# A change to a kernel

A Trainium2 kernel in Tile. Each change is traced through the code before it is run; then its result is given, and at the end why.

## The inputs

From the reference program:

~~~python
D_MODEL = 2048
BATCH = 1
SEQ = 1024
DEPTH = 1
DEC_BATCH = 8
DEC_SEQ = 8
PAST_LEN = 8192
PAGE_SIZE = 128
C_CONV = D_MODEL // 4
CONV_K = 31
DN_HEAD_DIM = 128
DN_HEADS = D_MODEL // 256
DN_WIDTH = DN_HEADS * DN_HEAD_DIM
DN_CONV_K = 4
DN_CHUNK = 64
MEM_HEADS = 4
MEM_HEAD_DIM = D_MODEL // 16
MEM_WIDTH = MEM_HEADS * MEM_HEAD_DIM
MEM_TOKENS = 256
MIX_WIDTH = C_CONV + DN_WIDTH + MEM_WIDTH
IN_SPLIT_SIZES = (C_CONV, C_CONV, C_CONV, 3 * DN_WIDTH, DN_WIDTH, DN_HEADS, DN_HEADS, MEM_WIDTH, MEM_WIDTH)
N_IN = 3 * C_CONV + 4 * DN_WIDTH + 2 * DN_HEADS + 2 * MEM_WIDTH
DEEPNORM_ALPHA = (2 * DEPTH) ** 0.25
DEEPNORM_BETA = (8 * DEPTH) ** -0.25
LN_EPS = 1e-5
NORM_EPS = 1e-6
kernel_name = "hymba_conformer_gdn_memory_step"
_first_inputs = setup_inputs
_narrow_inputs = setup_inputs
~~~

The reference program's inputs, by name, type and shape:

~~~text
x_prompt: float32 [1, 1024, 2048]
x_sample: float32 [8, 8, 2048]
mem_prompt: float32 [1, 256, 2048]
state_conv: float32 [1, 8, 30, 512]
state_qkv_conv: float32 [1, 8, 3, 3072]
state_delta: float32 [1, 8, 8, 128, 128]
cache_mem_k: float32 [1, 8, 256, 4, 128]
cache_mem_v: float32 [1, 8, 256, 4, 128]
w_in: float32 [1, 2048, 6672]
conv_w: float32 [1, 31, 512]
conv_b: float32 [1, 512]
conv_ln_g: float32 [1, 512]
conv_ln_b: float32 [1, 512]
qkv_conv_w: float32 [1, 4, 3072]
a_log: float32 [1, 8]
dt_bias: float32 [1, 8]
delta_norm_w: float32 [1, 128]
w_mem_k: float32 [1, 2048, 512]
w_mem_v: float32 [1, 2048, 512]
w_out: float32 [1, 2048, 2048]
ln_g: float32 [1, 2048]
ln_b: float32 [1, 2048]
~~~

## The kernel

This version passes the check below. Parts that the changes do not touch are left out, as marked.

~~~python
from collections import deque
from contextlib import ExitStack
import concourse.bass as bass
import concourse.tile as tile
from concourse import mybir
from concourse._compat import with_exitstack
F32 = mybir.dt.float32
F32R = mybir.dt.float32r
AF = mybir.ActivationFunctionType
ALU = mybir.AluOpType
AX = mybir.AxisListType
PSUM = bass.MemoryType.PSUM
DRAM = bass.MemoryType.DRAM
P = 128
KT = 16
NH = 8
DEPTH = 1
ALPHA = (2 * DEPTH) ** 0.25
LN_EPS = 1e-5
NORM_EPS = 1e-6
WB = 4
KEEP = 1
NSPLIT = 4 * 2 * 52 + 32 + 8 * KT
QSCALE = 128 ** -0.5
NTOK = (576, 512)
BANKS = (((0, 288), (288, 288)), ((0, 512),))
COL_GLU_A, COL_GLU_B, COL_CGATE = 0, 4, 8
COL_Q, COL_K, COL_V, COL_DGATE = 12, 20, 28, 36
COL_MQ, COL_MGATE = 44, 48
def ct_order():
    order = []
    for h in range(NH):
        order += [COL_K + h, COL_Q + h, COL_V + h, COL_DGATE + h]
    for j in range(4):
        order += [COL_GLU_A + j, COL_GLU_B + j]
    order += [COL_MQ + j for j in range(4)]
    order += [COL_MGATE + j for j in range(4)]
    order += [COL_CGATE + j for j in range(4)]
    return order
class Model:
    def __init__(self):
        self.clk = dict(PE=0.0, ACT=0.0, DVE=0.0, POOL=0.0, SP=0.0, DMA=0.0)
        self.rt = {}
    @staticmethod
    def key(x):
        return getattr(x, "tensor", x).name
    def ready(self, tiles):
        return max([self.rt.get(self.key(t), 0.0) for t in tiles], default=0.0)
    def run(self, eng, cost, out, ins):
        t = max(self.clk[eng], self.ready(ins))
        end = t + cost
        self.clk[eng] = end
        for o in out:
            k = self.key(o)
            self.rt[k] = max(self.rt.get(k, 0.0), end + 170)
def _free(x):
    n = 1
    for d in x.shape[1:]:
        n *= d
    return n
class Proxy:
    def __init__(self, model, name, eng):
        self._m, self._n, self._e = model, name, eng
# ... lines 64 to 96 left out
    def __init__(self, model):
        self.q = []
        self.m = model
    def add(self, g):
        self.q.append([g, ()])
# ... lines 102 to 126 left out
    def drain(self, cond):
        idle = 0
        while cond():
            if self.tick() == 0:
                self.m.clk["PE"] += 200
                idle += 1
                if idle > 5000:
                    raise RuntimeError("side work stuck")
@with_exitstack
def hybrid_step(ctx, tc, I, O):
    nc = tc.nc
    md = Model()
    act, dve, pool, pe, sp = (
        Proxy(md, n, e)
        for n, e in (("ACT", nc.scalar), ("DVE", nc.vector), ("POOL", nc.gpsimd), ("PE", nc.tensor), ("SP", nc.sync))
    )
    xp = ctx.enter_context(tc.tile_pool(name="xp", bufs=1))
    rawp = ctx.enter_context(tc.tile_pool(name="rawp", bufs=5))
    wp = ctx.enter_context(tc.tile_pool(name="wp", bufs=WB))
    psm = ctx.enter_context(tc.tile_pool(name="psm", bufs=4, space=PSUM))
    pss = ctx.enter_context(tc.tile_pool(name="pss", bufs=4, space=PSUM))
    drp = ctx.enter_context(tc.tile_pool(name="drp", bufs=1, space=DRAM))
    sctx = ExitStack()
    cst = sctx.enter_context(tc.tile_pool(name="cst", bufs=1))
    wk = sctx.enter_context(tc.tile_pool(name="wk", bufs=1))
# ... lines 152 to 154 left out
    def nm(s):
        uid[0] += 1
        return f"{s}{uid[0]}"
    wfree = [NW]
    fleet = []
    def W(shape, dt=F32, name="w", held=False):
        if not held:
            wfree[0] -= 1
            assert wfree[0] >= 0, name
        return wk.tile(shape, dt, tag="W", bufs=NW, name=nm(name))
    def T5(shape, dt=F32, name="t"):
        return wk.tile(shape, dt, tag="T5", bufs=N5, name=nm(name))
    def Z(shape, name="z"):
        return wk.tile(shape, F32, tag="Z", bufs=NZ, name=nm(name))
    tfree = [N5 + 4]
    def fr5(n):
        tfree[0] += n
    def room5(n, u):
        while tfree[0] < n + (0 if fleet[0] is u else KEEP):
            yield "B"
        tfree[0] -= n
    def fr(n=1):
        wfree[0] += n
    def room(n, last=None):
        while wfree[0] < n + (0 if last is None or last() else KEEP):
            yield "B"
        wfree[0] -= n
    live = [0]
    freed = [0.0] * 4
    def getps(name="ps"):
        while live[0] >= 4 or min(freed) > md.clk["PE"]:
            yield "B"
        freed.remove(min(freed))
        live[0] += 1
        return pss.tile([P, 512], F32, tag="s", name=nm(name))
    def getps2():
        while live[0] > 2 or sorted(freed)[1] > md.clk["PE"]:
            yield "B"
        out = []
        for _ in range(2):
            out.append((yield from getps()))
        return out
    def relps(n=1):
        live[0] -= n
        freed.extend([max(md.clk["ACT"], md.clk["DVE"]) + 100] * n)
    side = Side(md)
    def need(n=1):
        side.drain(lambda: wfree[0] < n)
    mixd = [drp.tile([KT, P, 1152 - 128 * p], F32, name=f"mx{p}") for p in range(2)]
    written = set()
    order = ct_order()
    def wsrc(ap):
        f = ap.rearrange("p k c -> p (k c)")
        return [("w", f[:, 0:1024], 1024), ("w", f[:, 1024:2048], 1024)]
# ... lines 209 to 230 left out
    XW = 8
    def load_more():
        while nload[0] < len(seq):
# ... lines 234 to 253 left out
            t = rawp.tile([P, 1024], F32, tag="raw", name=nm("raw"))
# ... lines 255 to 262 left out
    def take_x(kind):
        for i, (k, t) in enumerate(loaded):
            if k == kind:
                del loaded[i]
                return t
        raise RuntimeError("x not loaded")
    def done_raw(*last, cnt=outst):
        cnt[0] -= 1
        if cnt is xout:
            fr()
        md.clk["SP"] = max(md.clk["SP"], md.ready(last))
        load_more()
    Y = {}
# ... lines 276 to 278 left out
    def split_quarter():
        if cur[0] is None:
            if not loaded or loaded[0][0] != "w":
                return False
            cur[0] = loaded.popleft()[1]
            cur[1] = 0
# ... lines 285 to 287 left out
        if j < 0 or 8 <= j < 12:
            hi, lo = (wp.tile([P, 512], F32R, tag=x, bufs=WB, name=nm(x)) for x in ("wh", "wl"))
        elif j < 8:
            if j % 2 == 0:
                Y["held"] = Y["p"].tile([P, 2048], F32R, tag="y", bufs=8, name=nm("held"))
            hi, lo = (Y["held"][:, 1024 * (j % 2) + o:1024 * (j % 2) + o + 512] for o in (0, 512))
        else:
            assert nload[0] == len(seq)
            t = rawp.tile([P, 1024], F32R, tag="raw", name=nm("held"))
            hi, lo = t[:, 0:512], t[:, 512:1024]
        act.copy(out=hi, in_=s)
        dve.tensor_tensor(out=lo, in0=s, in1=hi.bitcast(F32), op=ALU.subtract)
        ready.append((hi, lo))
# ... lines 301 to 305 left out
    def ensure(n):
        while len(ready) < n:
            if not split_quarter():
                return
    def cvec(name, shape, src):
        t = cst.tile(shape, F32, name=name)
        sp.dma_start(out=t, in_=src)
        return t
# ... lines 314 to 321 left out
    wbr = cst.tile([P, KT, 32], F32, name="wbr")
    nc.vector.memset(wbr, 0.0)
    ident = cst.tile([P, P], F32, name="ident")
    ones = cst.tile([P, P], F32, name="ones")
    triu = cst.tile([P, P], F32, name="triu")
    tril = cst.tile([P, P], F32, name="tril")
    trilr = cst.tile([P, P], F32R, name="trilr")
    bl8r = cst.tile([P, P], F32R, name="bl8r")
    identr = cst.tile([P, P], F32R, name="identr")
    negr = cst.tile([P, P], F32R, name="negr")
    bu8 = cst.tile([P, P], F32, name="bu8")
    auq = cst.tile([P, P], F32, name="auq")
    LV = (1, 2, 4)
    mlev = {s: cst.tile([P, P], F32, name=f"mlev{s}") for s in LV}
    kab = cst.tile([P, 8], F32, name="kab")
    sgb = cst.tile([P, 8], F32, name="sgb")
    bm4 = cst.tile([P, 4], F32, name="bm4")
    cpm = cst.tile([P, 2], F32, name="cpm")
    kam = cst.tile([P, 1], F32, name="kam")
    sel16 = cst.tile([P, 16], F32, name="sel16")
    x0 = cst.tile([P, 4, 32], F32, name="x0")
    ubuf = [cst.tile([P, 4, P], F32, name=f"ubuf{i}") for i in range(3)]
    rbuf = [cst.tile([64, 4, 64], F32, name=f"rbuf{i}") for i in range(2)]
    powc = cst.tile([P, 8], F32, name="powc")
    nc.gpsimd.memset(ones, 1.0)
    nc.gpsimd.memset(powc[:, 0:4], -0.5)
    nc.gpsimd.memset(powc[:, 4:8], 0.5)
    def sel(out, in_, base, pattern, cm, fill=0.0):
        pool.affine_select(out=out, in_=in_, compare_op=ALU.is_ge, fill=fill, base=base, pattern=pattern,
                           channel_multiplier=cm)
    sel(triu, ones, 0, [[1, P]], -1)
    sel(tril, ones, -1, [[-1, P]], 1)
    sel(ident, triu, 0, [[-1, P]], 1)
    act.copy(out=trilr, in_=tril)
    pool.tensor_copy(out=identr, in_=ident)
    pool.tensor_scalar(out=negr, in0=tril, scalar1=-30000.0, scalar2=0.0, op0=ALU.mult, op1=ALU.add)
    def bat(x):
        return x.rearrange("p (b a t) -> p b a t", a=2, t=8)
    bl8 = W([P, P], name="bl8")
    for a in range(2):
        bu, bw = bat(bu8)[:, :, a, :], bat(bl8)[:, :, a, :]
        sel(bu, bat(ones)[:, :, a, :], 0, [[-16, 8], [0, 8]], 1)
        sel(bu, bu, 0, [[16, 8], [1, 8]], -1)
        sel(bw, bat(ones)[:, :, a, :], -1, [[-16, 8], [-1, 8]], 1)
        sel(bw, bw, 7, [[16, 8], [0, 8]], -1)
    pool.tensor_copy(out=auq, in_=bu8)
    nc.gpsimd.memset(bat(auq)[:, :, 0, :], 0.0)
    pool.tensor_copy(out=bl8r, in_=bl8)
    sel(kab, ones[:, 0:8], 0, [[-16, 8]], 1)
    sel(sgb, kab, 15, [[16, 8]], -1)
    sel(kab, kab, 7, [[16, 8]], -1)
    pool.tensor_tensor(out=sgb, in0=sgb, in1=kab, op=ALU.subtract)
    pool.tensor_tensor(out=sgb, in0=sgb, in1=kab, op=ALU.subtract)
    pool.tensor_tensor(out=bm4, in0=kab[:, 0:4], in1=kab[:, 4:8], op=ALU.add)
    for s in LV:
        nc.gpsimd.memset(mlev[s], 0.0)
        v = mlev[s].rearrange("p (b a u h v) -> p b a u h v", b=8, a=2, h=2, v=s)[:, :, 0, :, 1, :]
        for i in range(4 // s):
            sel(v[:, :, i], bat(ones)[:, :, 0, 0:s], -2 * s * i, [[-16, 8], [0, s]], 1)
            sel(v[:, :, i], v[:, :, i], 2 * s * i + s - 1, [[16, 8], [0, s]], -1)
    xqs = []
    for q in range(4):
        xq = W([P, 32, 16], name="xq")
        nc.gpsimd.memset(xq, 1.0)
        sel(xq, xq, -q, [[1, 32], [32, 16]], -4)
        sel(xq, xq, q, [[-1, 32], [-32, 16]], 4)
        xqs.append(xq)
    dgq = cst.tile([P, 320], F32, name="dgq")
    def skew(x, w):
        y = x.rearrange("p (r x) -> p r x", x=w)[:, :, 0:128]
        return y.rearrange("p r (g y) -> p r g y", y=32)[:, :, :, 0:8]
    for t in ubuf + rbuf + [dgq]:
        nc.gpsimd.memset(t, 0.0)
    nunit = [0]
    mbfree = [1]
    nea = cst.tile([P, NH], F32, name="nea")
    qctx = cst.tile([P, 24, 3], F32, name="qctx")
    qpo = cst.tile([P, 24, 3], F32, name="qpo")
    uctx = cst.tile([P, 4, 30], F32, name="uctx")
    mkd = drp.tile([2, P, 512], F32, name="mkd")
    mem = {}
    Sst = [None] * NH
    def bc(m, n=4):
        return m.unsqueeze(1).to_broadcast([m.shape[0], n, m.shape[1]])
    def bl(z, n, w):
        return z.unsqueeze(2).to_broadcast([z.shape[0], n, w])
    gates = [None, None]
    def gen_gates(p, psl):
        nt = NTOK[p]
        yield from room(1)
        e = W([P, nt], name="bdT", held=True)
        for (o, n), ps in zip(BANKS[p], psl):
            act.copy(out=e[:, o:o + n], in_=ps[:, 0:n])
        lhs = [e[:, 128 * c:128 * c + 128] for c in range(4)]
        if p == 0:
            es = T5([P, P], name="bds")
            src = psl[1][:, 224:288].rearrange("p (b t) -> p b t", t=8).unsqueeze(2).to_broadcast([P, 8, 2, 8])
            act.copy(out=bat(es), in_=src)
            lhs.append(es)
        relps(len(psl))
# ... lines 422 to 425 left out
        fr()
        yield from room(2)
        g0 = W([P, 5, 16], name="g0", held=True)
        if p == 1:
            nc.gpsimd.memset(g0[:, 4, :], 0.0)
        dve.tensor_copy(out=g0[:, 0:len(lhs), :], in_=pst[:, 0:16 * len(lhs)].rearrange("p (c n) -> p c n", n=16))
        relps()
        GT = cst.tile([P, 6, 40], F32, name=f"GT{p}")
        def G(i):
            return GT[:, i, :].rearrange("p (c h) -> p c h", h=NH)
# ... lines 436 to 456 left out
        gh = cst.tile([P, 40], F32R, name=f"gh{p}")
        gl = cst.tile([P, 40], F32, name=f"gl{p}")
        gf = GT[:, 1, :]
        act.copy(out=gh, in_=gf)
        dve.tensor_tensor(out=gl, in0=gf, in1=gh.bitcast(F32), op=ALU.subtract)
        if p == 0:
            gx = T5([P, 8, 8], name="gx")
            dve.tensor_tensor(out=gx, in0=bl(GT[:, 1, 32:40], 8, 8), in1=bc(kab, 8), op=ALU.mult)
        yield (GT, gl) + ((gx,) if p == 0 else ())
        ps = yield from getps()
# ... lines 467 to 474 left out
        if p == 0:
            egs = cst.tile([P, 8, 8], F32, name="egs")
            cs = cst.tile([P, 2, NH], F32, name="cs")
# ... lines 478 to 491 left out
    def transposes(ps, src, n=4, rows=P, cols=P):
        for c in range(n):
            pe.transpose(out=ps[0:cols, c * rows:(c + 1) * rows], in_=src[:, c * cols:(c + 1) * cols],
                         identity=ident[0:rows, 0:rows])
    def rscale(out, srcs, scales):
        for c, (x, s) in enumerate(zip(srcs, scales)):
            act.activation(out=out[:, c, :], in_=x, func=AF.Identity, scale=s)
    def g3(ps, n=4, w=P):
        return ps[:, 0:n * w].rearrange("p (c n) -> p c n", c=n)
    def put_mixed(p, k, m):
        yield (m,)
        yield from room(1)
        hi = W([P, NTOK[p]], F32R, name="mxh", held=True)
        act.copy(out=hi, in_=m)
        parts = (hi, m.bitcast(F32R))
        dve.tensor_tensor(out=parts[1], in0=m, in1=hi.bitcast(F32), op=ALU.subtract)
# ... lines 508 to 514 left out
    def evac_qkv(p, ci, psl):
        xr = wk.tile([P, 603], F32, tag="X", bufs=NX, name=nm("xr"))
        xs = xr[:, 515:603].rearrange("p (b t) -> p b t", t=11)
        if p == 0:
            nc.gpsimd.memset(xr[:, 0:3], 0.0)
            act.copy(out=xr[:, 3:291], in_=psl[0][:, 0:288])
            act.copy(out=xr[:, 291:515], in_=psl[1][:, 0:224])
            act.copy(out=xs[:, :, 3:11], in_=psl[1][:, 224:288].rearrange("p (b t) -> p b t", t=8))
            pool.tensor_copy(out=xs[:, :, 0:3], in_=scx[:, ci, :].rearrange("p (b t) -> p b t", t=3))
            pool.tensor_copy(out=qctx[:, ci, :], in_=xr[:, 512:515])
            pool.tensor_copy(out=scx[:, ci, :].rearrange("p (b t) -> p b t", t=3), in_=xs[:, :, 8:11])
        else:
            pool.tensor_copy(out=xr[:, 0:3], in_=qctx[:, ci, :])
            act.copy(out=xr[:, 3:515], in_=psl[0])
            pool.tensor_copy(out=qpo[:, ci, :], in_=xr[:, 512:515])
        return xr, xs
    def gen_conv4(p, ci, xr, xs, u, key):
        yield from room(1, lambda: fleet[0] is u)
        acc = W([P, NTOK[p]], name="cv", held=True)
        dve.tensor_scalar(out=acc[:, 0:512], in0=xr[:, 0:512], scalar1=qcw[:, ci, 0:1], scalar2=None, op0=ALU.mult)
# ... lines 535 to 553 left out
    def gen_k(u):
        p, h = u["p"], u["h"]
        while gates[p] is None or "ok_k" not in u:
            yield "B"
        gt = gates[p]
        u["gt"] = gt
        yield from room(2, lambda: fleet[0] is u)
        gmh = W([P, 4, P], F32R, name="gmh", held=True)
        gml = W([P, 4, P], F32R, name="gml", held=True)
# ... lines 563 to 565 left out
        yield (kT,)
        yield from room(1, lambda: fleet[0] is u)
        psK = yield from getps()
        transposes(psK, kT)
# ... lines 570 to 573 left out
        for c in range(4):
            jk = T5([P, P], name="jk")
            act.activation(out=jk, in_=psK[:, c * P:(c + 1) * P], func=AF.Square, accum_out=ss[:, c:c + 1])
        dve.tensor_tensor(out=kd, in0=g3(psK), in1=bl(gt["ed"][:, 0:4, h], 4, P), op=ALU.mult)
        relps()
        u["kd"] = kd
        yield (gmh, gml)
        psD = yield from getps()
        pe.matmul(out=psD.rearrange("p (c n) -> p c n", c=4), lhsT=identr, rhs=bc(negr), start=True, stop=False)
        pe.matmul(out=psD, lhsT=trilr, rhs=gmh.rearrange("p a b -> p (a b)"), start=False, stop=False)
        pe.matmul(out=psD, lhsT=trilr, rhs=gml.rearrange("p a b -> p (a b)"), start=False, stop=True)
        fr()
        D = W([P, 4, P], name="D", held=True)
        act.activation(out=D, in_=g3(psD), func=AF.Exp)
        relps()
        yield (z,)
# ... lines 590 to 595 left out
        yield
        yield from room(1, lambda: fleet[0] is u)
        psKK = yield from getps()
        for c in range(4):
# ... lines 600 to 604 left out
        yield (Dz,)
        yield from room(1, lambda: fleet[0] is u)
        Y = W([P, 4, P], name="Y", held=True)
        dve.tensor_tensor(out=Y, in0=g3(psKK), in1=Dz, op=ALU.mult)
        fr()
        relps()
        n = nunit[0]
        nunit[0] += 1
        ysc = drp.tile([4, 4, 32, 32], F32, tag="ysc", bufs=3, name=nm("ysc"))
        xsc = drp.tile([4, 4, 32, 32], F32, tag="xsc", bufs=3, name=nm("xsc"))
        yield (Y,)
        for b in range(4):
            sl = slice(32 * b, 32 * b + 32)
            sp.dma_start(out=ysc[:, b].rearrange("c j i -> j c i"), in_=Y[sl, :, sl])
        while mbfree[0] == 0:
            yield "B"
        mbfree[0] -= 1
        mb = wk.tile([P, 32, 32], F32, tag="MB", bufs=1, name=nm("mb"))
        for g in range(8):
            sp.dma_start(out=mb[g:P:8], in_=ysc.rearrange("c b j i -> (c b) j i"))
        yield from room5(3, u)
        X = T5([P, 4, 32], name="X")
        pool.tensor_copy(out=X, in_=x0)
        yield (mb,)
        nc.vector.memset(mb.rearrange("p j i -> p (j i)")[:, 0:1024:33], 1.0)
        tmp = T5([P, 4, 32], name="xt")
        for i in range(1, 32):
            dve.tensor_tensor(out=tmp[:, :, 0:i + 1], in0=bc(mb[:, 0:i + 1, i]), in1=X[:, :, 0:i + 1], op=ALU.mult)
            yield "R"
            dve.tensor_reduce(out=X[:, :, i], in_=tmp[:, :, 0:i + 1], axis=AX.X, op=ALU.add)
            yield "R"
        mbfree[0] += 1
        yield (X,)
        sp.dma_start(out=xsc.rearrange("c b (g q) i -> (c b g) (q i)", g=8), in_=X.rearrange("p q i -> p (q i)"))
        Uc = T5([P, 4, 32], name="Uc")
        sp.dma_start(out=Uc, in_=xsc.rearrange("c b j i -> (b j) c i"))
        yield (Uc,)
        Rc = T5([P, 4, 32], name="Rc")
        dve.transpose(out=Rc, in_=Uc)
        U = ubuf[n % 3]
        R = rbuf[n % 2]
        for b in range(4):
            sl = slice(32 * b, 32 * b + 32)
            act.copy(out=U[sl, :, sl], in_=Uc[sl])
        for b in range(2):
            sl = slice(32 * b, 32 * b + 32)
            act.copy(out=R[sl, :, sl], in_=Rc[sl])
        u["U"] = U
        yield (Uc, Rc)
        ps = yield from getps()
        for c in range(4):
            for q in range(2):
                e, o = 64 * q, 64 * q + 32
                pe.matmul(out=ps[o:o + 32, 32 * c:32 * c + 32], lhsT=Y[e:e + 32, c, o:o + 32], rhs=Rc[e:e + 32, c],
                          start=True, stop=True)
        Pc = T5([P, 4, 32], name="Pc")
        for o in (32, 96):
            act.copy(out=Pc[o:o + 32], in_=ps[o:o + 32, 0:P].rearrange("p (c n) -> p c n", c=4))
        relps()
        yield (Pc,)
        ps = yield from getps()
        for c in range(4):
            for q in range(2):
                e, o = 64 * q, 64 * q + 32
                pe.matmul(out=ps[e:e + 32, 32 * c:32 * c + 32], lhsT=Pc[o:o + 32, c], rhs=Uc[o:o + 32, c], start=True,
                          stop=True)
            pe.matmul(out=ps[32:64, 32 * c:32 * c + 32], lhsT=Uc[32:64, c], rhs=Pc[32:64, c], start=True, stop=True)
        fr5(3)
        dve.tensor_copy(out=R[32:64, :, 0:32], in_=ps[32:64, 0:P].rearrange("p (c n) -> p c n", c=4))
        for q in range(2):
            e, o = 64 * q, 64 * q + 32
            dve.tensor_copy(out=U[e:e + 32, :, o:o + 32], in_=ps[e:e + 32, 0:P].rearrange("p (c n) -> p c n", c=4))
        relps()
        yield (U, R)
        yield from room(1, lambda: fleet[0] is u)
        ps = yield from getps()
        for c in range(4):
            pe.matmul(out=ps[64:128, 64 * c:64 * c + 64], lhsT=Y[0:64, c, 64:128], rhs=R[:, c], start=True, stop=True)
        P6 = W([P, 4, 64], name="P6", held=True)
        act.copy(out=P6[64:128], in_=ps[64:128, 0:256].rearrange("p (c n) -> p c n", c=4))
        yield (P6,)
        for c in range(4):
            pe.matmul(out=ps[0:64, 256 + 64 * c:320 + 64 * c], lhsT=P6[64:128, c], rhs=U[64:128, c, 64:128],
                      start=True, stop=True)
        fr(2)
        dve.tensor_copy(out=U[0:64, :, 64:128], in_=ps[0:64, 256:512].rearrange("p (c n) -> p c n", c=4))
        relps()
        u["ok_U"] = True
    def gen_q(u):
        p, h = u["p"], u["h"]
        while "ok_q" not in u or "Dm" not in u:
            yield "B"
        qT, kT = u["qT"], u["kT"]
        yield (qT, kT, u["Dm"])
        yield from room(1, lambda: fleet[0] is u)
        psA = yield from getps()
        for c in range(4):
            pe.matmul(out=psA[:, c * P:(c + 1) * P], lhsT=kT[:, c * P:(c + 1) * P], rhs=qT[:, c * P:(c + 1) * P],
                      start=True, stop=True)
        A = W([P, 4, P], name="A", held=True)
        dve.tensor_tensor(out=A, in0=g3(psA), in1=u["Dm"], op=ALU.mult)
        fr()
        relps()
        u["A"] = A
        yield
        pq = yield from getps()
        transposes(pq, qT)
        cq = Z([P, 4], name="cq")
        for c in range(4):
            jk = T5([P, P], name="jk")
            act.activation(out=jk, in_=pq[:, c * P:(c + 1) * P], func=AF.Square, accum_out=cq[:, c:c + 1])
        relps()
        yield (cq,)
        dve.tensor_scalar(out=cq, in0=cq, scalar1=NORM_EPS, scalar2=NORM_EPS * P, op0=ALU.add, op1=ALU.mult)
        u["cq"] = cq
        u["ok_A"] = True
    def gen_v(u):
        while "ok_v" not in u or "sg" not in u:
            yield "B"
        yield (u["vT"],)
        psV = yield from getps()
        transposes(psV, u["vT"])
        vs = W([P, 4, P], name="vs", held=True)
        for c in range(4):
            act.activation(out=vs[:, c, :], in_=psV[:, c * P:(c + 1) * P], func=AF.Identity, scale=u["sg"][:, c:c + 1])
        relps()
        u["vs"] = vs
        u["ok_V"] = True
    def gen_chain(u):
# ... lines 734 to 736 left out
        gt = u["gt"]
        yield from room(1, lambda: fleet[0] is u)
        yield from room5(3, u)
        ot = W([P, 4, P], name="ot", held=True)
        yield (u["U"], u["A"], u["vs"], u["kd"])
        for c in range(4):
            cs = slice(c * P, (c + 1) * P)
            S = Sst[h]
            neg, eg = gt["neg"][:, c, h:h + 1], gt["eg"][:, c, h:h + 1]
            if S is None:
                r = u["vs"][:, c, :]
            else:
                psA = yield from getps()
                pe.matmul(out=psA[:, 0:P], lhsT=u["kT"][:, cs], rhs=S, start=True, stop=True)
                pe.matmul(out=psA[:, P:2 * P], lhsT=u["qT"][:, cs], rhs=S, start=True, stop=True)
                r = T5([P, P], name="r")
                dve.scalar_tensor_tensor(out=r, in0=psA[:, 0:P], scalar=neg, in1=u["vs"][:, c, :], op0=ALU.mult,
                                         op1=ALU.add)
                oi = T5([P, P], name="oi")
                act.activation(out=oi, in_=psA[:, P:2 * P], func=AF.Identity, scale=eg)
                relps()
                yield (r,)
            psW = yield from getps()
            pe.matmul(out=psW[:, 0:P], lhsT=u["U"][:, c, :], rhs=r, start=True, stop=True)
            ut = T5([P, P], name="ut")
            act.activation(out=ut, in_=psW[:, 0:P], func=AF.Identity, scale=u["B"][:, c:c + 1])
            relps()
# ... lines 764 to 767 left out
            Sn = wk.tile([P, P], F32, tag="S", bufs=NH + 2, name=nm("S"))
            if S is None:
                dve.tensor_copy(out=Sn, in_=psS[:, 0:P])
                dve.tensor_copy(out=ot[:, c, :], in_=psS[:, P:2 * P])
# ... lines 772 to 778 left out
        fr(5)
        fr5(3)
        if p == 1:
            sp.dma_start(out=O["delta_p"][h], in_=Sst[h])
        z = Z([P, 8], name="oz")
        for c in range(4):
            jk = T5([P, P], name="jk")
            act.activation(out=jk, in_=ot[:, c, :], func=AF.Square, accum_out=z[:, c:c + 1])
        yield (z,)
# ... lines 788 to 801 left out
        if p == 0:
            while "osT" not in u:
                yield "B"
            dve.tensor_tensor(out=m[:, 512:576], in0=u["osT"], in1=u["sgate"][:, 512:576], op=ALU.mult)
            fr5(1)
        fr()
        yield from put_mixed(p, 4 + h, m)
        inflight[0] -= 1
        fleet.remove(u)
    def gen_s(u):
        h = u["h"]
        while not ("ok_k" in u and "ok_q" in u and "ok_v" in u) or gates[0] is None:
            yield "B"
        gt = gates[0]
        kq, vx = u["kq"], u["vx"]
        S0 = []
        yield from room(3, lambda: fleet[0] is u)
        for i in range(2):
            t = W([P, 4, P], name="S0", held=True)
            sp.dma_start(out=t, in_=I["sdelta"][h][:, 4 * i:4 * i + 4, :])
            S0.append(t)
        yield from room5(8, u)
        gmh, gml = (T5([P, P], F32R, name=n) for n in ("gmsh", "gmsl"))
        pool.tensor_scalar(out=gmh, in0=bu8, scalar1=gt["gh"][:, 4, h:h + 1].bitcast(F32), scalar2=0.0, op0=ALU.mult,
                           op1=ALU.add)
        pool.tensor_scalar(out=gml, in0=bu8, scalar1=gt["gl"][:, 4, h:h + 1], scalar2=0.0, op0=ALU.mult, op1=ALU.add)
        yield (kq, vx)
        ps = yield from getps()
        pe.transpose(out=ps[:, 0:128], in_=kq, identity=ident)
        pe.transpose(out=ps[:, 128:256], in_=vx, identity=ident)
        z = Z([P, 8], name="sz")
        sq = T5([P, P], name="sqs")
        act.activation(out=sq, in_=ps[:, 0:128], func=AF.Square, accum_out=z[:, 0:1])
        kd = T5([P, P], name="kds")
        dve.tensor_scalar(out=kd, in0=ps[:, 0:128], scalar1=gt["ed"][:, 4, h:h + 1], scalar2=None, op0=ALU.mult)
        dve.tensor_scalar(out=z[:, 0:1], in0=z[:, 0:1], scalar1=NORM_EPS, scalar2=None, op0=ALU.add)
# ... lines 838 to 841 left out
        dve.tensor_scalar(out=cq, in0=z[:, 0:1], scalar1=NORM_EPS * P, scalar2=None, op0=ALU.mult)
        vs = T5([P, P], name="vss")
        dve.tensor_scalar(out=vs, in0=ps[:, 128:256], scalar1=z[:, 3:4], scalar2=None, op0=ALU.mult)
        relps()
        yield (gmh, gml)
        ps = yield from getps()
        pe.matmul(out=ps[:, 0:128], lhsT=bl8r, rhs=gmh, start=True, stop=False)
        pe.matmul(out=ps[:, 0:128], lhsT=bl8r, rhs=gml, start=False, stop=True)
        pe.matmul(out=ps[:, 128:256], lhsT=kq, rhs=kq, start=True, stop=True)
        D = T5([P, P], name="Ds")
        act.activation(out=D, in_=ps[:, 0:128], func=AF.Exp)
        Y, A = T5([P, P], name="Ys"), T5([P, P], name="As")
# ... lines 854 to 857 left out
        U, R = T5([P, P], name="Us"), T5([P, P], name="Rs")
# ... lines 859 to 861 left out
        ps = yield from getps()
        pe.transpose(out=ps[:, 0:128], in_=U, identity=ident)
        dve.tensor_copy(out=R, in_=ps[:, 0:128])
        relps()
        Yl, Pl = T5([P, P], name="Yl"), T5([P, P], name="Pl")
        for s in (2, 4):
            dve.tensor_tensor(out=Yl, in0=Y, in1=mlev[s], op=ALU.mult)
# ... lines 869 to 879 left out
            relps()
        fr5(3)
        yield tuple(S0)
        ps = yield from getps()
        for g in range(4):
            pe.matmul(out=ps[32 * g:32 * g + 32, 0:256], lhsT=kq[:, 32 * g:32 * g + 32],
                      rhs=S0[g // 2][:, 2 * (g % 2):2 * (g % 2) + 2, :].rearrange("p b v -> p (b v)"), start=True,
                      stop=True)
        fr5(2)
        r = T5([P, P], name="rs")
        dve.scalar_tensor_tensor(out=r, in0=ps[:, 0:128], scalar=gt["cs"][:, 0, h:h + 1], in1=vs, op0=ALU.mult,
                                 op1=ALU.add)
# ... lines 892 to 895 left out
        ps = yield from getps()
        pe.matmul(out=ps[:, 0:128], lhsT=U, rhs=r, start=True, stop=True)
        ut = T5([P, P], name="uts")
        dve.tensor_scalar(out=ut, in0=ps[:, 0:128], scalar1=B, scalar2=None, op0=ALU.mult)
        for i in range(2):
            rscale(S0[i], [S0[i][:, b, :] for b in range(4)], [gt["egs"][:, h, 4 * i + b:4 * i + b + 1] for b in range(4)])
        yield (ut,)
        pe.matmul(out=ps[:, 128:256], lhsT=A, rhs=ut, start=True, stop=True)
        o = T5([P, P], name="os")
        dve.tensor_tensor(out=o, in0=r, in1=ps[:, 128:256], op=ALU.add)
        relps()
        ux = W([P, 4, P], name="ux", held=True)
        rscale(ux, [ut] * 4, [bm4[:, r:r + 1] for r in range(4)])
        sq2 = T5([P, P], name="sqs")
        act.activation(out=sq2, in_=o, func=AF.Square, accum_out=z[:, 5:6])
        dve.scalar_tensor_tensor(out=z[:, 5:6], in0=z[:, 5:6], scalar=1.0 / P, in1=cq, op0=ALU.mult, op1=ALU.add)
        pool.tensor_tensor(out=z[:, 6:7], in0=z[:, 5:6], in1=powc[:, 0:1], op=ALU.pow)
        dve.tensor_scalar(out=o, in0=o, scalar1=z[:, 6:7], scalar2=None, op0=ALU.mult)
        yield (ux,)
        psl = yield from getps2()
        for v in range(0, 4, 2):
            for i in range(2):
                rows = slice(64 * i, 64 * i + 64)
                pe.matmul(out=psl[i][:, 128 * v:128 * v + 256], lhsT=kd[rows],
                          rhs=ux[rows, v:v + 2, :].rearrange("p a b -> p (a b)"), start=True, stop=True)
        for i in range(2):
            dve.tensor_tensor(out=S0[i], in0=S0[i], in1=g3(psl[i]), op=ALU.add)
        relps(2)
        fr()
# ... lines 925 to 929 left out
        ps = yield from getps()
        pe.transpose(out=ps[:, 0:128], in_=o, identity=ident)
        osT = T5([P, 8, 8], name="osT")
        act.activation(out=osT, in_=bat(ps[:, 0:128])[:, :, 1, :], func=AF.Identity, scale=dnw)
        relps()
# ... lines 935 to 938 left out
    def gen_cgroup(p, j, a_sb, sg, psl):
        st = convst[p]
        nt = NTOK[p]
        for (o, n), ps in zip(BANKS[p], psl):
# ... lines 943 to 950 left out
        u = wk.tile([P, 846], F32, tag="U", bufs=NU, name=nm("u"))
# ... lines 952 to 998 left out
    def lnsum(p, s):
        out = []
        for (o, n) in BANKS[p]:
            ps = yield from getps()
            pe.matmul(out=ps[:, 0:n], lhsT=ones, rhs=s[:, o:o + n], start=True, stop=True)
            out.append(ps)
        return out
# ... lines 1006 to 1040 left out
        for (o, n), ps in zip(BANKS[p], psl):
# ... lines 1042 to 1073 left out
    def gen_att(p, h, mq):
# ... lines 1075 to 1079 left out
        PT = [W([P, 4, P], name="PT", held=True) for _ in range(2)]
# ... lines 1081 to 1102 left out
        ps = yield from getps()
# ... lines 1104 to 1107 left out
        act.copy(out=om[:, 0:512], in_=ps)
# ... lines 1109 to 1161 left out
    def split_x(k, src, n):
        t = xp.tile([P, 1152], F32R, tag=f"x{k}", name=nm("x"))
        xh[k], xl[k] = t[:, 0:n], t[:, 576:576 + n]
        act.copy(out=xh[k], in_=src)
        dve.tensor_tensor(out=xl[k], in0=src, in1=xh[k].bitcast(F32), op=ALU.subtract)
    def load_mixed(p, k):
        assert (p, k) in written
        t = xp.tile([P, 1152], F32R, tag=f"x{k}", name=nm("x"))
        xfull[k], xh[k], xl[k] = t[:, 1024:1152], t[:, 0:512], t[:, 512:1024]
        n = 1152 - 128 * p
        sp.dma_start(out=t[:, 0:n].bitcast(F32), in_=mixd[p][k])
    def mm3(out, wh, wl, k, sl, first, last):
        pe.matmul(out=out, lhsT=wh, rhs=xh[k][:, sl], start=first, stop=False)
        pe.matmul(out=out, lhsT=wh, rhs=xl[k][:, sl], start=False, stop=False)
        pe.matmul(out=out, lhsT=wl, rhs=xh[k][:, sl], start=False, stop=last)
# ... lines 1177 to 1183 left out
        def gate(c0, st_set):
            need()
            s = W([P, nt], name="sgate")
            for (o, n), ps in zip(BANKS[p], psl):
                act.activation(out=s[:, o:o + n], in_=ps[:, 0:n], func=AF.Silu)
            st_set(s)
# ... lines 1190 to 1240 left out
    def gemm(p, t, prev_fin, xhook=None):
        psl = [None] * len(BANKS[p])
        for q in range(4):
# ... lines 1244 to 1246 left out
            for bi, (o, n) in enumerate(BANKS[p]):
                if psl[bi] is None:
                    psl[bi] = psm.tile([P, 512], F32, tag="m", name=nm("m"))
# ... lines 1250 to 1263 left out
    def bd_group(out, k0, xs):
        for i, x in enumerate(xs):
            pe.matmul(out=out[32 * i:32 * i + 32, 0:x.shape[1]], lhsT=wbr[:, k0 + i, :], rhs=x, start=(k0 == 0),
                      stop=(k0 + 4 == KT))
    psbd = [next_ps for next_ps in (pss.tile([P, 512], F32, tag="s", name=nm("bd")) for _ in range(2))]
    live[0] += 2
    del freed[:2]
    ps0 = [psm.tile([P, 512], F32, tag="m", name=nm("m")) for _ in range(2)]
# ... lines 1272 to 1301 left out
    def load_mem():
        r = take_x("KV")
        need(4)
        for i in range(2):
            src = r[:, 512 * i:512 * i + 512]
            mh = W([P, 512], F32R, name="mh")
            ml = W([P, 512], F32R, name="ml")
            act.copy(out=mh, in_=src)
            dve.tensor_tensor(out=ml, in0=src, in1=mh.bitcast(F32), op=ALU.subtract)
            mhl.append([t.rearrange("p (k t) -> p k t", k=2) for t in (mh, ml)])
        done_raw(mh, ml)
    def run_mem(prev_fin):
# ... lines 1314 to 1316 left out
        bank = [(pss if i > 1 else psm).tile([P, 512], F32, tag="mmss"[i], name=nm("mm")) for i in range(4)]
# ... lines 1318 to 1368 left out
    def reload_mem():
        need(4)
        mkT = [W([P, 2, 256], name="mkT") for _ in range(2)]
        mvs = [W([P, 512], name="mvs") for _ in range(2)]
        for i in range(2):
            sp.dma_start(out=mkT[i].rearrange("p c n -> p (c n)"), in_=mkd[i])
            sp.dma_start(out=mvs[i], in_=O["mem_v"][i * P:(i + 1) * P])
        mem["kT", 1], mem["v", 1] = mkT, mvs
# ... lines 1377 to 1391 left out
    def prefetch_b(q):
        need(2)
        for k in (2 * q, 2 * q + 1):
            early.append(W([P, 512], name="xw"))
            sp.dma_start(out=early[k], in_=I["xb"][:, k, :])
    def refill_m(q):
        for k in range(4 * q, 4 * q + 4):
            load_mixed(0, k)
    pb = []
    for t in range(1, 52):
# ... lines 1402 to 1404 left out
        if t == 51:
            side.drain(lambda: live[0] > 3)
            pb.append(pss.tile([P, 512], F32, tag="s", name=nm("bd")))
# ... lines 1408 to 1420 left out
    def open_out():
        side.drain(lambda: side.q)
        sctx.close()
        yp = ctx.enter_context(tc.tile_pool(name="yp", bufs=1))
        Y["p"] = yp
        Y["g"], Y["b"] = (yp.tile([P, 2048], F32, name=n) for n in ("lng", "lnb"))
        for k in "gb":
            sp.dma_start(out=Y[k], in_=I["ln" + k].partition_broadcast(P))
        Y["eps"] = yp.tile([P, 1], F32, name="epsc")
        i0 = yp.tile([P, 64], F32, name="i0")
        Y["id"] = yp.tile([P, 64], F32R, name="idr")
# ... lines 1432 to 1436 left out
    def load_xt(g, cb, i, o, rows):
        cs = slice(cb * 512, cb * 512 + 512)
        t = Y["p"].tile([P, 512], F32, tag="xt", bufs=6, name=nm("xt"))
        sp.dma_start(out=t[0:rows], in_=I["xs"][:, cs] if rows == 64 else I["xp"][g * 512 + o:g * 512 + o + P, cs])
        return t
    def residual(rows, cb, y, bst, t, b):
        ycb = y[0:rows, cb * 512:cb * 512 + 512]
        dve.scalar_tensor_tensor(out=ycb, in0=t[0:rows], scalar=ALPHA, in1=b[0:rows], op0=ALU.mult, op1=ALU.add)
        return bst[0:rows, cb, :], ycb
    def gen_sample(cb, y, bst, t, b):
        z = Y["p"].tile([P, 512], F32R, tag="zs", bufs=1, name=nm("zs"))
        act.copy(out=z[64:128], in_=b[64:128])
        yield (z,)
        b2 = psm.tile([P, 512], F32, tag="m", name=nm("om"))
        pe.matmul(out=b2[0:64], lhsT=Y["id"][64:128], rhs=z[64:128], start=True, stop=True)
        yield (b2,)
        st = residual(64, cb, y, bst, t, b)
        dve.tensor_tensor(out=st[1], in0=st[1], in1=b2[0:64], op=ALU.add)
        yield from gen_ln(64, cb, st, y, bst, O["y_s"])
    def ln_stats(rows, bst):
        mv = Y["p"].tile([P, 2], F32, tag="mv", bufs=6, name=nm("mv"))
        rs = Y["p"].tile([P, 2], F32, tag="rs", bufs=6, name=nm("rs"))
        r, nmr, mean = rs[0:rows, 0:1], rs[0:rows, 1:2], mv[0:rows, 0:1]
        dve.bn_aggr(out=mv[0:rows], in_=bst[0:rows])
        yield (mv,)
        act.activation(out=r, in_=mv[0:rows, 1:2], func=AF.Sqrt, bias=Y["eps"][0:rows])
        yield (rs,)
        dve.reciprocal(out=r, in_=r)
        dve.scalar_tensor_tensor(out=nmr, in0=mean, scalar=-1.0, in1=r, op0=ALU.mult, op1=ALU.mult)
        return r, nmr, mean
# ... lines 1467 to 1485 left out
    def finish_out(y, bst, xt, bank):
        o, src = residual(P, 3, y, bst, xt, bank)
        dve.bn_stats(out=o, in_=src)
        mv = Y["p"].tile([P, 2], F32, tag="mv", bufs=6, name=nm("mv"))
        rs = Y["p"].tile([P, 2], F32, tag="rs", bufs=6, name=nm("rs"))
# ... lines 1491 to 1494 left out
        def center(c):
            yc, gc = (t[:, c[0]:c[1]] for t in (y, Y["g"]))
            dve.scalar_tensor_tensor(out=yc, in0=yc, scalar=mean, in1=gc, op0=ALU.subtract, op1=ALU.mult)
        def store(c):
            sp.dma_start(out=O["y_p"][512 + 3 * P:512 + 4 * P, c[0]:c[1]], in_=y[:, c[0]:c[1]])
# ... lines 1500 to 1519 left out
    for g in range(2):
        tiles = [(i * P, P) for i in range(4)] + ([(512, 64)] if g == 0 else [])
        ys, bst = [None] * 5, [None] * 5
        for cb in range(4):
# ... lines 1524 to 1528 left out
            for i in idx:
                tag = ("mmmss" if nblk == 0 else "mmsss")[i]
                bank[i] = (psm if tag == "m" else pss).tile([P, 512], F32, tag=tag, name=nm("om"))
            def out3(i, k, wh, wl):
                b, (o, rows) = bank[i], tiles[i]
                if rows == 64:
                    pe.matmul(out=b, lhsT=xfull[k], rhs=wh, start=(k == 0), stop=False)
                    pe.matmul(out=b, lhsT=xfull[k], rhs=wl, start=False, stop=(k == KT - 1))
                    return
                sl = slice(o, o + rows)
                pe.matmul(out=b, lhsT=xh[k][:, sl], rhs=wh, start=(k == 0), stop=False)
                pe.matmul(out=b, lhsT=xl[k][:, sl], rhs=wh, start=False, stop=False)
                pe.matmul(out=b, lhsT=xh[k][:, sl], rhs=wl, start=False, stop=(k == KT - 1))
            def done(i):
                o, rows = tiles[i]
                if cb == 0:
                    ys[i] = Y["p"].tile([P, 2048], F32, tag="y", bufs=8, name=nm("y"))
                    bst[i] = Y["p"].tile([P, 4, 6], F32, tag="bst", bufs=10, name=nm("bst"))
                if rows == 64:
                    side.add(gen_sample(cb, ys[i], bst[i], xt[i], bank[i]))
                    return
                st = residual(rows, cb, ys[i], bst[i], xt[i], bank[i])
                side.add(gen_ln(P, cb, st, ys[i], bst[i], O["y_p"][g * 512 + o:g * 512 + o + P, :]))
# ... lines 1552 to 1583 left out
_OUTS = {
# ... lines 1585 to 1592 left out
    def chan(x):
        return x.T.reshape(16, 128, -1).transpose(1, 0, 2)
# ... lines 1595 to 1638 left out
def kernel(**inputs):
    import concourse.bacc as _bacc
    from concourse.bass_utils import run_bass_kernel_spmd as _run
    arrays = {f"in_{k}_dram": v for k, v in layout(inputs).items()}
    nc = _bacc.Bacc("TRN2", target_bir_lowering=False, num_devices=1)
    I = {k[3:-5]: nc.dram_tensor(k, v.shape, mybir.dt.from_np(v.dtype), kind="ExternalInput").ap()
         for k, v in arrays.items()}
    O = {k: nc.dram_tensor(f"out_{k}_dram", s, F32, kind="ExternalOutput").ap() for k, s in _OUTS.items()}
    with tile.TileContext(nc) as tc:
        hybrid_step(tc, I, O)
    r = _run(nc, [arrays], core_ids=[0])
    return unlayout({k: r.results[0][f"out_{k}_dram"] for k in _OUTS})
~~~

## The check

Each version is built for the chip and then run in the instruction-level simulator with its race detector on. The run must end, and the outputs must be finite and agree with the reference within bounds. A version can fail by a data race, a semaphore race, a deadlock, NaN or inf, wrong values, a read of memory that it has not written, or a refusal by the build. The simulator fills memory that was never written with NaN and refuses most reads of bytes that still belong to an earlier tile. Tile gives a tile its slot at its first write; tiles of one tag take their slots in the order in which the code first writes them, while other ready work may be reordered; a deadlock over slots is found when the kernel is built.

## Change 1, to the kernel above

~~~diff
--- before.py
+++ after.py
@@ -341,7 +341,6 @@
     sel16 = cst.tile([P, 16], F32, name="sel16")
     x0 = cst.tile([P, 4, 32], F32, name="x0")
     ubuf = [cst.tile([P, 4, P], F32, name=f"ubuf{i}") for i in range(3)]
-    rbuf = [cst.tile([64, 4, 64], F32, name=f"rbuf{i}") for i in range(2)]
     powc = cst.tile([P, 8], F32, name="powc")
     nc.gpsimd.memset(ones, 1.0)
     nc.gpsimd.memset(powc[:, 0:4], -0.5)
@@ -390,7 +389,7 @@
     def skew(x, w):
         y = x.rearrange("p (r x) -> p r x", x=w)[:, :, 0:128]
         return y.rearrange("p r (g y) -> p r g y", y=32)[:, :, :, 0:8]
-    for t in ubuf + rbuf + [dgq]:
+    for t in ubuf + [dgq]:
         nc.gpsimd.memset(t, 0.0)
     nunit = [0]
     mbfree = [1]
@@ -642,52 +641,43 @@
         Rc = T5([P, 4, 32], name="Rc")
         dve.transpose(out=Rc, in_=Uc)
         U = ubuf[n % 3]
-        R = rbuf[n % 2]
         for b in range(4):
             sl = slice(32 * b, 32 * b + 32)
             act.copy(out=U[sl, :, sl], in_=Uc[sl])
-        for b in range(2):
-            sl = slice(32 * b, 32 * b + 32)
-            act.copy(out=R[sl, :, sl], in_=Rc[sl])
         u["U"] = U
         yield (Uc, Rc)
-        ps = yield from getps()
-        for c in range(4):
-            for q in range(2):
-                e, o = 64 * q, 64 * q + 32
-                pe.matmul(out=ps[o:o + 32, 32 * c:32 * c + 32], lhsT=Y[e:e + 32, c, o:o + 32], rhs=Rc[e:e + 32, c],
-                          start=True, stop=True)
-        Pc = T5([P, 4, 32], name="Pc")
-        for o in (32, 96):
-            act.copy(out=Pc[o:o + 32], in_=ps[o:o + 32, 0:P].rearrange("p (c n) -> p c n", c=4))
-        relps()
-        yield (Pc,)
-        ps = yield from getps()
-        for c in range(4):
-            for q in range(2):
-                e, o = 64 * q, 64 * q + 32
-                pe.matmul(out=ps[e:e + 32, 32 * c:32 * c + 32], lhsT=Pc[o:o + 32, c], rhs=Uc[o:o + 32, c], start=True,
-                          stop=True)
-            pe.matmul(out=ps[32:64, 32 * c:32 * c + 32], lhsT=Uc[32:64, c], rhs=Pc[32:64, c], start=True, stop=True)
-        fr5(3)
-        dve.tensor_copy(out=R[32:64, :, 0:32], in_=ps[32:64, 0:P].rearrange("p (c n) -> p c n", c=4))
-        for q in range(2):
-            e, o = 64 * q, 64 * q + 32
-            dve.tensor_copy(out=U[e:e + 32, :, o:o + 32], in_=ps[e:e + 32, 0:P].rearrange("p (c n) -> p c n", c=4))
-        relps()
-        yield (U, R)
         yield from room(1, lambda: fleet[0] is u)
         ps = yield from getps()
         for c in range(4):
-            pe.matmul(out=ps[64:128, 64 * c:64 * c + 64], lhsT=Y[0:64, c, 64:128], rhs=R[:, c], start=True, stop=True)
-        P6 = W([P, 4, 64], name="P6", held=True)
-        act.copy(out=P6[64:128], in_=ps[64:128, 0:256].rearrange("p (c n) -> p c n", c=4))
-        yield (P6,)
+            x = 128 + 64 * c
+            for e, o in ((0, 32), (64, 96)):
+                pe.matmul(out=ps[o:o + 32, 32 * c:32 * c + 32], lhsT=Y[e:e + 32, c, o:o + 32], rhs=Rc[e:e + 32, c],
+                          start=True, stop=True)
+            pe.matmul(out=ps[32:64, x:x + 64], lhsT=Rc[32:64, c], rhs=Y[32:64, c, 64:128], start=True, stop=True)
+            for e in (0, 32):
+                pe.matmul(out=ps[64:128, x + e:x + e + 32], lhsT=Y[e:e + 32, c, 64:128], rhs=Rc[e:e + 32, c],
+                          start=True, stop=(e == 32))
+        Pc = W([P, 384], name="Pc", held=True)
+        act.copy(out=Pc[32:64], in_=ps[32:64, 0:384])
+        act.copy(out=Pc[96:128, 0:P], in_=ps[96:128, 0:P])
+        yield (Pc,)
         for c in range(4):
-            pe.matmul(out=ps[0:64, 256 + 64 * c:320 + 64 * c], lhsT=P6[64:128, c], rhs=U[64:128, c, 64:128],
+            x, v = 128 + 64 * c, 384 + 32 * c
+            pe.matmul(out=ps[64:128, x:x + 32], lhsT=Pc[32:64, x:x + 64], rhs=Pc[32:64, 32 * c:32 * c + 32],
+                      start=False, stop=True)
+            for e, o in ((0, 32), (64, 96)):
+                pe.matmul(out=ps[e:e + 32, v:v + 32], lhsT=Pc[o:o + 32, 32 * c:32 * c + 32], rhs=Uc[o:o + 32, c],
+                          start=True, stop=True)
+        fr5(3)
+        act.copy(out=Pc[64:128, 128:384], in_=ps[64:128, 128:384])
+        for e, o in ((64, 96), (0, 32)):
+            dve.tensor_copy(out=U[e:e + 32, :, o:o + 32], in_=ps[e:e + 32, 384:512].rearrange("p (c n) -> p c n", c=4))
+        yield (U, Pc)
+        for c in range(4):
+            pe.matmul(out=ps[0:64, 128 + 64 * c:192 + 64 * c], lhsT=Pc[64:128, 128 + 64 * c:192 + 64 * c], rhs=U[64:128, c, 64:128],
                       start=True, stop=True)
         fr(2)
-        dve.tensor_copy(out=U[0:64, :, 64:128], in_=ps[0:64, 256:512].rearrange("p (c n) -> p c n", c=4))
+        dve.tensor_copy(out=U[0:64, :, 64:128], in_=ps[0:64, 128:384].rearrange("p (c n) -> p c n", c=4))
         relps()
         u["ok_U"] = True
     def gen_q(u):
~~~

### Trace

1. The diff, hunk by hunk.
 - Hunk 1: the two `rbuf` tiles `[64, 4, 64]` leave pool `cst`.
 - Hunk 2: the zeroing loop covers only `ubuf + [dgq]`.
 - Hunk 3, in `gen_k`: R, its copies from Rc, the first two PSUM tiles and the T5 tile `Pc` go.
 - One PSUM tile `ps` (one bank, 512 fp32 columns) now holds every product: columns 0-127, 128-383 with `x = 128 + 64 * c`, and 384-511 with `v = 384 + 32 * c`.
 - `P6` (W, `[P, 4, 64]`) becomes `Pc` (W, `[P, 384]`). A `start=False` matmul onto `ps[64:128, x:x + 32]` is new.

2. Removed names. The printed uses of `rbuf` are its creation, the memset loop and `R = rbuf[n % 2]`, and all three go. `gen_s` has its own `R` from `T5`. SBUF use falls by 2 × 4 × 64 × 4 = 2048 bytes per partition, so no space question arises.

3. Slot accounts. `room(1)` precedes `Pc`, one held W tile as `P6` was; `fr(2)` after the last matmul covers Y and Pc. A W slot already takes `[P, 4, P]`, 512 columns, so 384 fit. T5 tiles are X, tmp, Uc and Rc, one fewer than before, and `fr5(3)` comes after the code of the last Uc and Rc reads. The single `getps()` is matched by one `relps()`. These counts agree.

4. Does the algebra hold? Write Y0, Y1 for `Y[0:32, c, 64:128]` and `Y[32:64, c, 64:128]`.
 - Before, R held Rc0 and Rc1 on its diagonal and R10 = Uc1ᵀ·Pc below. So P6[:, 0:32] = Y0ᵀ·Rc0 + Y1ᵀ·R10, and P6[:, 32:64] = Y1ᵀ·Rc1.
 - Now `lhsT=Rc[32:64, c], rhs=Y[32:64, c, 64:128]` gives Rc1ᵀ·Y1 = Uc1·Y1. Used as `lhsT=Pc[32:64, x:x + 64]` against the old Pc block, it gives Y1ᵀ·Uc1ᵀ·Pc = Y1ᵀ·R10.
 - The e = 0 matmul gives Y0ᵀ·Rc0 at x..x+31, and e = 32 gives Y1ᵀ·Rc1 at x+32..x+63. The algebra is right provided the `start=False` matmul really adds onto e = 0's result.

5. Are the operands legal and written? Both operands of each matmul start on the same partition: 0, 32, 64 or 96. Widths are 32 or 64 columns, all in one bank.
 - `Pc[32:64, 0:384]` comes from `ps[32:64, 0:384]`: columns 0-127 from the e = 0 products, 128-383 from the x products.
 - `Pc[96:128, 0:P]` comes from `ps[96:128, 0:128]`.
 - `Pc[64:128, 128:384]` is read from PSUM columns the e loop wrote in full.
 - `U[64:96, :, 96:128]` is written from `ps[64:96, 384:512]`, written at v.
 No unwritten byte is read.

6. Can engines collide on this bank? ACT copies, DVE copies and PE writes all use it. Tile's same-bank tracking serializes pairs of two engines within a tensor, so the last matmul on `ps[0:64, 128:384]` follows the earlier ACT reads of `ps[32:64, 0:384]` and the DVE reads. This closes for different engines.

7. TensorE against itself: the e = 0 matmul uses rows 0-31 and the e = 32 matmul rows 32-63, both into quadrants 2 and 3 of one bank, back to back. The Trainium skill's PSUM page says different row tiles may not write one bank at the same time and that software must prevent it; queue order is not enough there. Quadrant 1 likewise gets rows 0-31 and then 32-63. This is a possible overlap whose detection by the check is not shown. It stays open as a second risk.

8. Does the accumulation find its written-bits? The relevant line is `start=True, stop=(e == 32)` in the e loop, then `start=False, stop=True` later. The Trainium skill's PSUM page states that a first matmul clears the bits, not the data, over the whole 2 KiB bank in each quadrant it writes; a later matmul without it adds where the bit is set and overwrites where it is clear.
 - c = 0, x = 128: the (64, 96) product clears quadrant 3 and sets columns 0-31 there. The e = 0 product clears quadrants 2 and 3 and sets 128-159. The e = 32 product clears quadrants 2 and 3 again and sets 160-191. Columns 128-159 now have clear bits.
 - c = 1, x = 192: the same pattern clears everything in quadrants 2 and 3 again and ends with only 224-255 set.
 - c = 3, x = 320: after the e = 32 product only columns 352-383 are set in quadrants 2 and 3.

9. The second loop. c = 0 writes `ps[64:128, 128:160]` with `start=False`; the bits there are clear, so the data is replaced by Y1ᵀ·R10 and Y0ᵀ·Rc0 is lost. Next, `ps[64:96, 384:416]` with `start=True` clears quadrant 2 again. c = 1 meets clear bits at 192-223, c = 2 at 256-287, c = 3 at 320-351. No chunk keeps its Y0 term. Could the c = 3 group survive as the last one? Its own e = 32 start follows its e = 0 product, so no.

10. Does the loss reach an output? `act.copy(out=Pc[64:128, 128:384], ...)` takes the incomplete block, and the last matmul forms `U[0:64, :, 64:128]` from it. U is `lhsT=u["U"][:, c, :]` in `gen_chain`, for every head and both passes, and drives the delta-rule output and state. The lost term couples tokens 0-31 to tokens 64-127 of each chunk at first order, while the kernel splits operands into high and low parts to hold fp32 accuracy. Everything stays finite: the stale-free PSUM data is real, only incomplete.

11. Is the earlier form subject to this? There the P6 products were one matmul each with `start=True, stop=True`, with no addition in PSUM. The change introduces the interleaved groups.

12. Weighing. The written-bit loss happens on every schedule, since TensorE writes land in issue order; the row-tile overlap of step 7 is possible but its report is uncertain. Space, slots, reads and operand shapes close. The forecast is a run that ends with finite but wrong outputs.

Verdict before the run: it gives wrong values (chance of passing: 6 in 100).

### Result

The version failed with a data race.

~~~text
PsumBankConflict: PSUM bank conflict (core 0): PE WRITE(ps290_1942) and the earlier PE WRITE(ps290_1942) both use PSUM bank 7, partitions 32-63, and nothing orders them: the earlier instruction is PE instruction #922 and engine PE is only synchronized with PE instructions through #884. PSUM collision: two Tensor Engine matmuls from different row tiles (stationary operands at SBUF partitions 0 and 32, tiling mode 32x32) write the same PSUM bank quadrant (partitions 32-63 and 32-63) without ordering. The PE array runs different row tiles of one tiling mode concurrently; on trn2 this is NRT error 1004 (PSUM_COLLISION) at 4 or more fp32 columns per matmul and silently wrong sums at 1-2 columns.
Prior Instruction I-1943 :  PE Matmult wait:S[DVE_49]>=253 out=[dt.float32@ps290_1942_set+16384:[[512, 32], [1, 32]]] in=[dt.float32@Rc283_1909_set:[[128, 32], [1, 32]], dt.float32@Y111_807_set+32:[[512, 32], [1, 32]]] start_tensor_calc=True stop_tensor_calc=True tile_size=(32, 32) tile_position=(0, 32) 
Current Instruction I-1945 :  PE Matmult out=[dt.float32@ps290_1942_set+16512:[[512, 32], [1, 64]]] in=[dt.float32@Y111_807_set+16448:[[512, 32], [1, 64]], dt.float32@Rc283_1909_set+4096:[[128, 32], [1, 32]]] start_tensor_calc=True stop_tensor_calc=True tile_size=(32, 32) tile_position=(32, 32) 
~~~

## Trying a fix

Step 7 found it: I-1943 and I-1945 are the c = 0 writes with `lhsT=Y[0:32]` and `lhsT=Rc[32:64]` into `ps[32:64]`. Quadrants 2 and 3 repeat the slip in both loops. A repair must separate or order row tiles, and also cure steps 8-9's flags.

~~~diff
--- before.py
+++ after.py
@@ -648,5 +648,5 @@
         yield (Uc, Rc)
         yield from room(1, lambda: fleet[0] is u)
-        ps = yield from getps()
+        ps, px = yield from getps2()
         for c in range(4):
             x = 128 + 64 * c
@@ -654,29 +654,31 @@
                 pe.matmul(out=ps[o:o + 32, 32 * c:32 * c + 32], lhsT=Y[e:e + 32, c, o:o + 32], rhs=Rc[e:e + 32, c],
                           start=True, stop=True)
-            pe.matmul(out=ps[32:64, x:x + 64], lhsT=Rc[32:64, c], rhs=Y[32:64, c, 64:128], start=True, stop=True)
-            for e in (0, 32):
-                pe.matmul(out=ps[64:128, x + e:x + e + 32], lhsT=Y[e:e + 32, c, 64:128], rhs=Rc[e:e + 32, c],
-                          start=True, stop=(e == 32))
+            pe.matmul(out=px[64:128, x:x + 32], lhsT=Y[0:32, c, 64:128], rhs=Rc[0:32, c], start=(c == 0), stop=False)
+            pe.matmul(out=px[32:64, x:x + 64], lhsT=Rc[32:64, c], rhs=Y[32:64, c, 64:128], start=True, stop=True)
         Pc = W([P, 384], name="Pc", held=True)
-        act.copy(out=Pc[32:64], in_=ps[32:64, 0:384])
+        act.copy(out=Pc[32:64, 0:P], in_=ps[32:64, 0:P])
+        act.copy(out=Pc[32:64, 128:384], in_=px[32:64, 128:384])
         act.copy(out=Pc[96:128, 0:P], in_=ps[96:128, 0:P])
         yield (Pc,)
         for c in range(4):
             x, v = 128 + 64 * c, 384 + 32 * c
-            pe.matmul(out=ps[64:128, x:x + 32], lhsT=Pc[32:64, x:x + 64], rhs=Pc[32:64, 32 * c:32 * c + 32],
-                      start=False, stop=True)
+            pe.matmul(out=px[64:128, x:x + 32], lhsT=Pc[32:64, x:x + 64], rhs=Pc[32:64, 32 * c:32 * c + 32],
+                      start=False, stop=False)
+            pe.matmul(out=px[64:128, x + 32:x + 64], lhsT=Y[32:64, c, 64:128], rhs=Rc[32:64, c],
+                      start=False, stop=(c == 3))
             for e, o in ((0, 32), (64, 96)):
                 pe.matmul(out=ps[e:e + 32, v:v + 32], lhsT=Pc[o:o + 32, 32 * c:32 * c + 32], rhs=Uc[o:o + 32, c],
                           start=True, stop=True)
         fr5(3)
-        act.copy(out=Pc[64:128, 128:384], in_=ps[64:128, 128:384])
+        act.copy(out=Pc[64:128, 128:384], in_=px[64:128, 128:384])
         for e, o in ((64, 96), (0, 32)):
             dve.tensor_copy(out=U[e:e + 32, :, o:o + 32], in_=ps[e:e + 32, 384:512].rearrange("p (c n) -> p c n", c=4))
+        relps()
         yield (U, Pc)
         for c in range(4):
-            pe.matmul(out=ps[0:64, 128 + 64 * c:192 + 64 * c], lhsT=Pc[64:128, 128 + 64 * c:192 + 64 * c], rhs=U[64:128, c, 64:128],
+            pe.matmul(out=px[0:64, 128 + 64 * c:192 + 64 * c], lhsT=Pc[64:128, 128 + 64 * c:192 + 64 * c], rhs=U[64:128, c, 64:128],
                       start=True, stop=True)
         fr(2)
-        dve.tensor_copy(out=U[0:64, :, 64:128], in_=ps[0:64, 128:384].rearrange("p (c n) -> p c n", c=4))
+        dve.tensor_copy(out=U[0:64, :, 64:128], in_=px[0:64, 128:384].rearrange("p (c n) -> p c n", c=4))
         relps()
         u["ok_U"] = True
~~~

Between ACT reads, each quadrant of `ps` and `px` now takes one row tile. In quadrants 2 and 3 of `px` only c = 0 starts, so Y0ᵀ·Rc0 keeps its bits until the later addition, and the Y1ᵀ·Rc1 columns overwrite clear bits. `getps2()` is matched by two `relps()` calls. Holding two of four banks could starve side work or shift the schedule, but no new bank wait occurs while they are held, so passing is likely. Chance of passing: 84 in 100.

The patched version passed the check.

The run confirms the two-bank layout and new flags together; neither was tested alone, and the patched version was not run on a chip. The patch cures the fault, keeps `rbuf` out, and gives up the single PSUM tile; the Y1ᵀ·Rc1 products now wait for the `Pc` copies. "Quadrants 2 and 3 repeat the slip in both loops" is false: in the second loop only quadrant 2 met two row tiles.

## Why change 1 failed

The Trainium skill's PSUM page decides: different row tiles of one tiling mode may not write one bank × quadrant without ordering, and disjoint columns do not help. A chip is harmed too: that page measured error 1004 at 4 or more columns, and these write 32 and 64. The kernel before the change gave the 32-column products two tiles of their own, in each of which a quadrant met at most one row tile.

The trace in hindsight. Step 7 named the place, "Quadrant 1 likewise gets rows 0-31 and then 32-63", and cited the deciding rule, but left it "a second risk". Step 12 then ranked it below the written-bit loss on the ground that "its report is uncertain". The check names its race detector, no wait stands between the two lines, and they are issued in the first trip, before any `start=False` matmul: the collision is certain by the rule and met first.

Step 7 also did not list the second loop, where `ps[64:128, x:x + 32]` from rows 32-63 and `ps[64:96, v:v + 32]` from rows 96-127 share quadrant 2. Their stationary operands are 64 and 32 columns wide, so whether they are of one tiling mode, as the message's rule says, is not shown (not run). The patched version puts them in different banks.

The written-bit loss of steps 8 and 9 follows from the PSUM page, but no run showed it alone. The patched version still adds with `start=False`; in quadrants 2 and 3 of `px` the only start is `start=(c == 0)`, so no later start clears the bits of a partial sum.

To carry over. When matmuls are merged into one PSUM tile, list for each 32-partition quadrant the start partition of every stationary operand that writes it; two different row tiles of one tiling mode with no wait or explicit drain between them are a collision, whatever their columns and queue order.
